# A change to a kernel

A Trainium2 kernel in Tile. Each change is traced through the code before it is run; then its result is given, and at the end why.

## The inputs

From the reference program:

~~~python
D_MODEL = 1024
BATCH = 1
SEQ = 256
DEPTH = 2
N_MIXERS = 2
N_CONV_LAYERS = (DEPTH + 1) // 2
N_ATTN_LAYERS = DEPTH // 2
D_FF = 2816
CONV_WIDTH = 31
N_HEADS = 16
HEAD_DIM = D_MODEL // N_HEADS
D_ATTN = N_HEADS * HEAD_DIM
BLOCK_Q = 128
RMS_EPS = 1e-6
LN_EPS = 1e-5
_first_inputs = first_inputs
_narrow_inputs = first_inputs
DEPTH_2 = 1
MLA_HEADS = 8
MLA_NOPE = 128
MLA_ROPE = 64
MLA_V = 128
Q_LORA = 384
KV_LORA = 256
MOBA_HEADS = 8
MOBA_HD = 128
MOBA_BLOCK = 256
MOBA_TOPK = 3
MOBA_QCHUNK = 32
Q_BLOCK = 128
CONV_W = 3
ROPE_THETA = 10000.0
EPS = 1e-6
NEG = -1e30
N_BRANCH = 2
OFF_QLAT = 0
OFF_KVLAT = OFF_QLAT + Q_LORA
OFF_KPE = OFF_KVLAT + KV_LORA
OFF_MOBA = OFF_KPE + MLA_ROPE
OFF_GATE = OFF_MOBA + 3 * MOBA_HEADS * MOBA_HD
IN_COLS = OFF_GATE + N_BRANCH * D_MODEL
F32 = jnp.float32
DEPTH_3 = 1
ATT_HEADS = 8
ATT_HEAD_DIM = 64
ATT_QK_WIDTH = ATT_HEADS * 2 * ATT_HEAD_DIM
ATT_V_WIDTH = ATT_HEADS * 2 * ATT_HEAD_DIM
SSD_EXPAND = 2
SSD_HEAD_DIM = 64
def setup_inputs(seed=0):
    out = dict(first_inputs(seed))
    for name, value in second_inputs(seed + 1).items():
        if name != "x":
            out[name + "_2"] = value
    for name, value in third_inputs(seed + 2).items():
        if name != "x":
            out[name + "_3"] = value
    return out
def setup_inputs(seed=0):
    import zlib
    import numpy as np
    out = dict(_drawn_inputs(seed))
    spreads = {}
    factors = {'attn_norm_2': 8.0,
     'b_gate_2': 8.0,
     'q_norm_2': 8.0,
     'w_uq_2': 8.0,
     'kv_norm_2': 8.0,
     'w_o_mla_2': 2.685,
     'w_o_moba_2': 2.929,
     'ffn_norm_2': 8.0,
     'conv_b_2': 8.0,
     'conv_b_3': 3.359,
     'ssd_norm_w_3': 3.728,
     'lambda_q1_3': 3.079,
     'lambda_k1_3': 3.336,
     'lambda_q2_3': 3.204,
     'lambda_k2_3': 5.418,
     'subln_w_3': 8.0,
     'norm_ffn_w_3': 2.777,
     'b_group_router_3': 5.216,
     'b_expert_router_3': 8.0,
     'final_norm_w_3': 2.75}
    for name, (base, spread) in spreads.items():
        noise = np.random.default_rng([zlib.crc32(name.encode()), seed]).standard_normal(out[name].shape)
        drawn = base * np.exp(spread * noise) if base else spread * noise
        out[name] = jnp.asarray(drawn.astype(out[name].dtype))
    for name, factor in factors.items():
        out[name] = (out[name] * factor).astype(out[name].dtype)
    return out
~~~

## The kernel

This version passes the check below. Parts that the changes do not touch are left out, as marked.

~~~python
# ... lines 1 to 6 stand in the diff
from concourse import mybir
from concourse.bass import ds
F = mybir.dt.float32
R32 = mybir.dt.float32r
I32 = mybir.dt.int32
AF = mybir.ActivationFunctionType
OP = mybir.AluOpType
AX = mybir.AxisListType
ET = mybir.EngineType
PSUM = bass.MemoryType.PSUM
P = 128
T = 256
# ... lines 19 to 25 stand in the diff
SUB = 1024
UNITS = 24
NT = 10
NA = 7
NPE = (8, 10, 12, 12, 14, 14, 18, 28)
HF = 2
LAG3 = 0
LATE = 4
WHOLE = ("up2", "wo1", "pw2", "bssd", "in2b", "omla", "out2")
NUB = 4
WV = (2, 6, 9, 11, 13)
LAGS = 1
# ... lines 38 to 43 stand in the diff
    pieces, c = [], 0
    if kp < kc:
        for c in range(0, len(sizes), 2):
            for k in range(0, kc, kp):
                pieces += [(c, c + 1, k, k + kp), (c + 1, c + 2, k, k + kp)]
        return pieces
    for n in sizes:
        pieces.append((c, c + n, 0, kc))
        c += n
    return pieces
def _pack_lin(w, cols, sizes, kp):
# ... lines 55 to 57 left out
    for c0, c1, k0, k1 in pieces:
        idx = np.concatenate(cols[c0:c1])
        blk = w[k0 * P:k1 * P][:, idx].reshape(k1 - k0, P, c1 - c0, P)
        parts.append(blk.transpose(1, 2, 0, 3).reshape(-1))
# ... lines 62 to 75 left out
def _plan():
# ... lines 77 to 84 left out
    sq = dict(kc=8, cols=_chunks(8), sizes=k8(8), kp=8)
# ... lines 86 to 120 left out
PCOLS = {}
def _param_cols(i=None):
    spec = []
    def add(name, n, f=None):
# ... lines 125 to 193 left out
RC = {}
# ... lines 195 to 207 left out
        RC[n] = (off, a.shape[1])
        off += a.shape[1]
    return np.ascontiguousarray(np.concatenate([a for _, a in parts], 1).astype(np.float32))
def prepare(i):
# ... lines 212 to 258 left out
    wr = np.concatenate([i["w_group_router_3"][0], i["w_expert_router_3"][0]], 1)
# ... lines 260 to 265 left out
ALL = ("b1_0_ffn0", "b1_0_mix", "b1_0_ffn1", "b1_1_ffn0", "b1_1_mix", "b1_1_ffn1",
       "b2_attn", "b2_ffn", "b3_mix", "moe")
def run(gen):
    for _ in gen:
        pass
def weave(n, first, second, fill, per, lag=1):
    got = []
    for i in range(n + lag):
        if i < n:
            got.append(first(i))
        if i >= lag:
            second(i - lag, got[i - lag])
        for _ in range(per):
            next(fill, None)
def newton(nc, v, y, t):
    nc.vector.tensor_scalar(out=y.bitcast(I32), in0=v.bitcast(I32), scalar1=1, scalar2=None,
                            op0=OP.logical_shift_right)
    nc.vector.tensor_scalar(out=y.bitcast(I32), in0=y.bitcast(I32), scalar1=-1.0, scalar2=1597463007.0,
                            op0=OP.mult, op1=OP.add)
    for _ in range(3):
        nc.vector.tensor_tensor(out=t, in0=y, in1=y, op=OP.mult)
        nc.vector.scalar_tensor_tensor(out=t, in0=t, scalar=-0.5, in1=v, op0=OP.mult, op1=OP.mult)
        nc.vector.scalar_tensor_tensor(out=y, in0=t, scalar=1.5, in1=y, op0=OP.add, op1=OP.mult)
# ... lines 289 to 294 stand in the diff
    def nm(self, s):
        self.n += 1
        return f"{s}_{self.n}"
    def tl(self, pool, shape, tag, dt=F, bufs=None):
        kw = {} if bufs is None else dict(bufs=bufs)
        return pool.tile(shape, dt, tag=tag, name=self.nm(tag), **kw)
    def chunks(self, n):
        us = [self.tl(self.up, [P, 4, T], "u") for _ in range((n + 3) // 4)]
        return [us[c // 4][:, c % 4] for c in range(n)]
    def tokens(self):
        return [self.tl(self.up, [P, D], "u") for _ in range(2)]
    def sm(self, tag, shape=(P, T), bufs=None, dt=F):
        return self.tl(self.sp, list(shape), tag, dt, bufs)
    def pa(self):
        return self.tl(self.pp, [P, 512], "pa", bufs=NPA)
    def pl(self):
        return self.tl(self.pp, [P, 512], "pl", bufs=8 - NPA)
    def col(self, name, j=0, n=1):
        o = PCOLS[name][0] + j
        return self.pc[:, o:o + n]
    def cst(self, name, a=0, b=None):
        o, n = CC[name]
        return _const(self.cc, self.cz, o + a, o + (n if b is None else b))
    def load_split(self, dram, off, blocks, width=P):
        nc = self.nc
        L = blocks * width
        raw = self.tl(self.wp, [P, SLOT], "raw", bufs=3)
# ... lines 322 to 324 left out
        tiles = []
        for a in range(0, blocks, per):
            n = min(per, blocks - a) * width
            wh = self.tl(self.wp, [P, SUB], "wh", R32)
            wl = self.tl(self.wp, [P, SUB], "wl", R32)
            src = raw[:, a * width:a * width + n]
            nc.scalar.activation(wh[:, :n], src, AF.Copy)
            nc.vector.tensor_tensor(out=wl[:, :n], in0=src, in1=wh[:, :n].bitcast(F), op=OP.subtract)
            tiles.append((wh, wl))
        def get(i):
            wh, wl = tiles[i // per]
# ... lines 336 to 342 stand in the diff
        pack = name not in WHOLE
        off = 0
        todo = []
        for c0, c1, k0, k1 in _lin_pieces(kc, s["sizes"], s["kp"]):
            n = (c1 - c0) * (k1 - k0)
            if c0 >= c_from and (c_to is None or c0 < c_to):
                todo.append((c0, c1, k0, k1, off))
# ... lines 350 to 353 left out
        def load():
            if len(got) < len(todo):
                c0, c1, k0, k1, off = todo[len(got)]
                got.append(self.load_split(self.ap["w_" + name], off, (c1 - c0) * (k1 - k0)))
                self.unhook()
        def mm(c, k, get, c0, k0, k1):
            wh, wl = get((c - c0) * (k1 - k0) + k - k0)
            x = xk(k)
            if one:
                st = k == 0 and not (pack and (c - c_from) % 2)
                nc.tensor.matmul(ps[c], lhsT=wh, rhs=x[:, :T], start=st, stop=False, skip_group_check=True)
# ... lines 365 to 377 left out
        if wide:
            for _ in range(wide):
                load()
            head, todo = todo[:wide], todo[wide:]
# ... lines 382 to 387 left out
            for c0, c1, *_ in head:
                epi([(c, ps.pop(c)) for c in range(c0, c1)])
            del got[:]
            yield
        for i, (c0, c1, k0, k1, off) in enumerate(todo):
            while len(got) <= i + AHEAD:
                n = len(got)
                load()
                if len(got) == n:
                    break
            get = got[i]
            for c in range(c0, c1):
                if k0 == 0:
# ... lines 401 to 406 stand in the diff
    def linear_tok(self, name, xk, epi):
        nc = self.nc
        kc, ncols, kp, N = TOK[name]
        dram = self.ap["w_" + name]
        off = 0
        for g in range(N // ncols):
            pt = [self.pl(), self.pl()]
            for k0 in range(0, kc, kp):
                get = self.load_split(dram, off, kp, ncols)
                off += P * kp * ncols
                for k in range(k0, k0 + kp):
                    wh, wl = get(k - k0)
                    x = xk(k)
# ... lines 420 to 430 left out
    def t(self):
        return self.sm("t", bufs=NT)
# ... lines 433 to 435 left out
    def evac(self, pss, outs, rb=None):
# ... lines 437 to 447 left out
    def resid2(self, scale):
        nc = self.nc
        def epi(items):
# ... lines 451 to 458 left out
    def resid(self, scale, bias=None):
        nc = self.nc
        def epi(items):
            for c, p in items:
                if bias is not None:
                    t = self.t()
                    nc.scalar.activation(t, p, AF.Identity, scale=scale, bias=self.col(bias, c))
                    nc.vector.tensor_tensor(out=self.x[:, c], in0=self.x[:, c], in1=t, op=OP.add)
                else:
                    nc.vector.scalar_tensor_tensor(out=self.x[:, c], in0=p, scalar=scale, in1=self.x[:, c],
                                                   op0=OP.mult, op1=OP.add)
        return epi
    def split(self, src, dst, scale=None):
        nc = self.nc
        hi, lo = dst[:, :T], dst[:, T:2 * T]
# ... lines 474 to 480 left out
    def split_units(self, n):
        us = [self.tl(self.up, [P, 2, 2 * T], "u", R32) for _ in range((n + 1) // 2)]
# ... lines 483 to 492 left out
            nc.tensor.matmul(ps, lhsT=self.cst("ones"), rhs=q, start=k == 0, stop=k == len(srcs) - 1)
# ... lines 494 to 558 left out
            nc.tensor.matmul(ps[:, t:t + 1], lhsT=r[:, t * P:(t + 1) * P], rhs=self.cst("ident", 0, 1),
                             start=t == 0, stop=True, skip_group_check=True)
        nc.vector.tensor_copy(rc, ps[:, 0:2])
        return rc
    def tok_epi(self, v, rc=None):
        nc = self.nc
        def epi(g, t, ps):
# ... lines 566 to 571 left out
    def ffn(self, l, j):
        nc = self.nc
        xk, r = self.scaled(f"g{l}{2 * j}")
        hs = self.split_units(22)
        def epi(items):
# ... lines 577 to 584 left out
    def conv_module(self):
        nc = self.nc
        xk, r = self.scaled("g01")
# ... lines 588 to 592 left out
        sb = self.sm("sb", (P, 1), 1)
        nc.vector.tensor_reduce(out=sb, in_=self.col("b_dw", 0, 7), axis=AX.X, op=OP.add)
        pb = self.pa()[:, 0:1]
        nc.tensor.matmul(pb, lhsT=self.cst("ones"), rhs=sb, start=True, stop=True)
# ... lines 597 to 615 left out
                nc.tensor.matmul(pm, lhsT=self.cst("ones"), rhs=y[j], start=j == 0, stop=j == 6)
        def epi(items):
# ... lines 618 to 628 left out
        nc.scalar.activation(shift, pm, AF.Identity, scale=1.0 / n7, bias=sb)
        taps(7)
        sums = self.pa()
        one = self.cst("ones", 0, 1)
# ... lines 633 to 640 left out
        for t in range(2):
            nc.tensor.matmul(sums[:, 2 + t:3 + t], lhsT=y[7][:, t * P:(t + 1) * P], rhs=one, start=False, stop=True,
                             skip_group_check=True)
        ln = self.sm("ln", (P, 10), 1)
        mu, m2, v, r2, tmp = (ln[:, 2 * a:2 * a + 2] for a in range(5))
# ... lines 646 to 661 left out
    def stick(self):
        nc = self.nc
        xk, r = self.scaled("g11")
# ... lines 665 to 670 left out
        def epi(items):
# ... lines 672 to 722 left out
    def softmax(self, parts, scale):
# ... lines 724 to 726 left out
        for i, (qa, ka) in enumerate(parts):
            nc.tensor.matmul(ps[:, 0:P], lhsT=qa[:, 0:P], rhs=ka[:, 0:P], start=i == 0, stop=i == n - 1,
                             skip_group_check=True)
            nc.tensor.matmul(ps[:, P:384], lhsT=qa[:, P:T], rhs=ka, start=False, stop=i == n - 1,
                             skip_group_check=True)
        s = self.sm("a384", (P, 384), NA)
        nc.vector.scalar_tensor_tensor(out=s, in0=ps[:, :384], scalar=-scale, in1=self.cst("big"), op0=OP.mult,
                                       op1=OP.add)
# ... lines 735 to 747 left out
            nc.tensor.transpose(pt[:, b * P:(b + 1) * P], s[:, b * P:(b + 1) * P], self.cst("ident"))
# ... lines 749 to 757 left out
    def attend(self, s, v, h, dst):
# ... lines 759 to 761 left out
        nc.tensor.matmul(pv, lhsT=v[0][:, h * P:(h + 1) * P], rhs=st[:, 0:T], start=True, stop=True,
                         skip_group_check=True)
        nc.tensor.matmul(pv[:, P:T], lhsT=v[1][:, h * P:(h + 1) * P], rhs=st[:, T:384], start=False, stop=True,
                         skip_group_check=True)
        self.split(pv, dst)
    def second_attn(self):
        nc = self.nc
        rt = self.chunks(4)
        for a in range(4):
            nc.scalar.dma_start(rt[a], self.ap["rope2"][:, a * T:(a + 1) * T])
        xk, r, _, finish = self.renormed("fg1", "an2")
# ... lines 773 to 790 left out
        for _ in range(PRE2):
# ... lines 792 to 816 left out
        ga = self.chunks(8)
        gb = self.chunks(8)
# ... lines 819 to 821 left out
        yb = self.split_units(8)
        def head_b(h):
            return self.weights([(qb[h], kb[h])], 128 ** -0.5)
        fill = chain(fill, self.gated("omla", ya, ga), self.gates("in2g", xk, gb, bias, 8, r))
        weave(8, head_b, lambda h, s: self.attend(s, vb, h, yb(h)), fill, 1)
        finish()
        run(fill)
        self.merge(ga, "omoba", yb, gb, "out2")
    def gates(self, name, xk, dst, bias, c0, r=None):
        nc = self.nc
        def epi(items):
            ts = [dst[c - c0] for c, _ in items]
            if r is not None:
                self.evac([p for _, p in items], ts, r)
            for t, (c, p) in zip(ts, items):
                kw = {} if bias is None else dict(bias=bias(c))
                nc.scalar.activation(t, p if r is None else t, AF.Tanh, scale=0.5, **kw)
        return self.linear(name, xk, epi, c0, c0 + 8)
    def gated(self, name, y, g):
        nc = self.nc
        def epi(items):
# ... lines 843 to 849 stand in the diff
            ts = [self.t() for _ in items]
            for t, (c, p) in zip(ts, items):
                nc.vector.scalar_tensor_tensor(out=t, in0=gb[c], scalar=1.0, in1=p, op0=OP.add, op1=OP.mult)
            for t, (c, _) in zip(ts, items):
                nc.vector.tensor_tensor(out=t, in0=t, in1=ga[c], op=OP.add)
# ... lines 855 to 861 stand in the diff
        for u in us:
            nc.gpsimd.memset(u[:, :pad], 0.0)
        return us
    def short_conv(self, us, taps, cw, cb, stride, cs, outs):
        nc = self.nc
        for u, c, o in zip(us, cs, outs):
            nc.scalar.activation(o, u[:, 0:T], AF.Identity, scale=self.col(cw, c), bias=self.col(cb, c))
        for q in range(1, taps):
            for u, c, o in zip(us, cs, outs):
                nc.vector.scalar_tensor_tensor(out=o, in0=u[:, q:q + T], scalar=self.col(cw, q * stride + c), in1=o,
                                               op0=OP.mult, op1=OP.add)
    def second_ffn(self):
# ... lines 874 to 877 left out
        def epi(items):
            j = items[0][0] // 2
            us = [ub[(2 * j) % NUB], ub[(2 * j + 1) % NUB]]
            for u, (_, p) in zip(us, items):
# ... lines 882 to 888 left out
        for i, _ in enumerate(self.linear("down2", hs, self.resid2(1.0), one=False)):
# ... lines 890 to 918 left out
    def third_mix(self):
# ... lines 920 to 937 left out
        for _ in range(2):
# ... lines 939 to 954 left out
        xk = self.normed(r, g12)
# ... lines 956 to 970 left out
        nc.scalar.activation(e, e, AF.Exp, scale=-1.0)
# ... lines 972 to 997 left out
        pn = self.pa()
        for t in range(2):
            nc.tensor.transpose(pn[:, 32 * t:32 * t + 32], cs[0:32, t * P:(t + 1) * P], self.cst("ident", 0, 32)[0:32])
# ... lines 1001 to 1006 left out
        ss = self.sm("ss", (P, 2, 8), 1)
# ... lines 1008 to 1020 left out
        def head2(h, s0):
# ... lines 1022 to 1024 left out
            nc.tensor.matmul(pv[:, 0:P], lhsT=st[:, 0:P], rhs=v[0][:, hs], start=True, stop=True,
                             skip_group_check=True)
            nc.tensor.matmul(pv[:, P:T], lhsT=st[:, P:T], rhs=v[0][:, hs], start=False, stop=False,
                             skip_group_check=True)
            nc.tensor.matmul(pv[:, P:T], lhsT=st[:, T:384], rhs=v[1][:, hs], start=False, stop=True,
                             skip_group_check=True)
# ... lines 1031 to 1034 left out
        ga = self.chunks(8)
        xc = self.chunks(32)
        ub = self.conv_bufs(3)
        def epi_x(items):
            cs = [c for c, _ in items]
            us = [ub[c % NUB] for c in cs]
# ... lines 1041 to 1063 left out
                nc.tensor.transpose(pt[:, t * P:(t + 1) * P], a, self.cst("ident"))
            self.split(pt[:, :T], ats(h), sub8)
        run(fill)
        gb = self.chunks(8)
# ... lines 1068 to 1095 left out
        def half(i):
            g = i // 2
            if i % 2 == 0:
                next(zp)
                pc = self.pa()
                nc.tensor.matmul(pc[:, P:384], lhsT=Bm[g][:, 0:P], rhs=Cm[g], start=True, stop=True,
                                 skip_group_check=True)
                nc.tensor.matmul(pc[:, 0:P], lhsT=Bm[g][:, P:T], rhs=Cm[g][:, P:T], start=False, stop=True,
                                 skip_group_check=True)
# ... lines 1105 to 1108 left out
            for hh in range(2):
                h = 2 * i + hh
                sg = sg2[:, hh * T:(hh + 1) * T]
                nc.tensor.matmul(sg, lhsT=sel[:, h:h + 1].to_broadcast([64, P]), rhs=hl, start=hh == 0, stop=True,
                                 skip_group_check=True)
# ... lines 1114 to 1122 left out
        def half2(i, ws):
            g = i // 2
            py = self.pa()[:, :T]
            for hh, w in enumerate(ws):
                h = 2 * i + hh
                b = 64 * hh
                nc.tensor.matmul(py[b:b + 64, :], lhsT=xdt(0, h), rhs=w[:, P:384], start=True, stop=False,
                                 skip_group_check=True)
                nc.tensor.matmul(py[b:b + 64, P:T], lhsT=xdt(1, h), rhs=w[:, 0:P], start=False, stop=True,
                                 skip_group_check=True)
# ... lines 1133 to 1135 left out
            sq = self.t()
# ... lines 1137 to 1148 left out
        for i in range(16 + LAGS):
            if i < 16:
                got.append(half(i))
            if i > LAGS:
                half3(i - LAGS - 1, sqs[i - LAGS - 1])
            if i >= LAGS:
                sqs.append(half2(i - LAGS, got[i - LAGS]))
            if i in WV:
                next(fill)
# ... lines 1158 to 1161 left out
        self.route_consts()
        run(fill)
        ys = self.split_units(16)
        for g in range(8):
            pr = self.pa()[:, :T]
            for t in range(2):
                nc.tensor.matmul(pr[:, t * P:(t + 1) * P], lhsT=r8[:, 8 * t + g:8 * t + g + 1].to_broadcast([P, P]),
                                 rhs=self.cst("ident"), start=t == 0, stop=True, skip_group_check=True)
            for c in (2 * g, 2 * g + 1):
# ... lines 1171 to 1177 stand in the diff
        nc.scalar.dma_start(self.rcn[:, :sum(n for _, n in RC.values())], self.ap["rconst"])
# ... lines 1179 to 1219 stand in the diff
        w8 = lambda: self.t()[:, :16].rearrange("p (t e) -> p t e", t=2)
        def first_max(vals, n, rev, oh, m, tmp):
            V.tensor_reduce(out=m, in_=vals, axis=AX.X, op=OP.max)
            V.tensor_tensor(out=tmp, in0=vals, in1=b2(m, n), op=OP.is_equal)
            V.tensor_tensor(out=tmp, in0=tmp, in1=rev.unsqueeze(1).to_broadcast([P, 2, n]), op=OP.mult)
            sm = self.t()[:, :2]
            V.tensor_reduce(out=sm, in_=tmp, axis=AX.X, op=OP.max)
            V.tensor_tensor(out=oh, in0=tmp, in1=b2(sm, n), op=OP.is_equal)
        gl, el = lg[:, :, 0:8], lg[:, :, 8:72]
        oh8, gm = w8(), tile1("gm", [P, 2])
        first_max(gl, 8, rk("rev8"), oh8, gm, w8())
        V.tensor_scalar(out=oh8, in0=oh8, scalar1=1.0, scalar2=1e30, op0=OP.subtract, op1=OP.mult)
        ml = w64()
        for t in range(2):
            V.tensor_tensor(out=ml[:, t].rearrange("p (g e) -> p g e", g=8),
                            in0=el[:, t].rearrange("p (g e) -> p g e", g=8),
                            in1=oh8[:, t].unsqueeze(2).to_broadcast([P, 8, 8]), op=OP.add)
        oa, ob, ca = (tile1(n, [P, 2, 64]) for n in ("oa", "ob", "ca"))
        m1, m2 = tile1("m1", [P, 2]), tile1("m2", [P, 2])
        first_max(ml, 64, rk("rev64"), oa, m1, w64())
        V.scalar_tensor_tensor(out=ml, in0=oa, scalar=-3e30, in1=ml, op0=OP.mult, op1=OP.add)
        first_max(ml, 64, rk("rev64"), ob, m2, w64())
        V.tensor_tensor(out=ca, in0=oa, in1=ob, op=OP.add)
        pc = self.pa()
        for t in range(2):
# ... lines 1245 to 1258 stand in the diff
        V.tensor_reduce(out=rank, in_=gt, axis=AX.X, op=OP.add)
        V.tensor_scalar(out=oi[:, 0:NBLK], in0=rk("jmap", p=64), scalar1=rank, scalar2=None, op0=OP.is_equal)
        pf = self.pa()
# ... lines 1262 to 1270 stand in the diff
        V.tensor_tensor(out=cn[:, 2:3], in0=cn[:, 0:1], in1=cn[:, 1:2], op=OP.add)
        po = self.pa()[0:1, 0:NBLK]
        nc.tensor.matmul(po, lhsT=cn[:, 1:2], rhs=oi[:, 0:NBLK], start=True, stop=True)
        fo = self.t()[0:1, 0:NBLK]
        V.tensor_tensor(out=fo, in0=po, in1=rk("smap", p=1), op=OP.add)
        io = tile1("io", [1, NBLK], I32)
        V.tensor_scalar(out=io, in0=fo, scalar1=512.0, scalar2=None, op0=OP.min)
        pw = tile1("pw", [P, 4, 2])
        pt = self.pa()
        for t in range(2):
            nc.tensor.matmul(pt[:, t * 64:t * 64 + 64], lhsT=rk("slt"), rhs=ca[:, t], start=t == 0, stop=True,
                             skip_group_check=True)
        nc.tensor.matmul(pt[:, 64:128], lhsT=self.cst("ones"), rhs=ca[:, 0], start=False, stop=True,
                         skip_group_check=True)
        st = self.t()[:, 0:64]
        px = self.pa()[:, 0:64]
        nc.tensor.matmul(px, lhsT=cn[:, 0:1].to_broadcast([64, P]), rhs=rk("slt64", 0, 64, 64), start=True, stop=True)
        S.copy(st, px)
        pm = w64()
        V.tensor_tensor(out=pm, in0=pt[:, 0:128].rearrange("p (t e) -> p t e", t=2),
                        in1=st.unsqueeze(1).to_broadcast([P, 2, 64]), op=OP.add)
        for j, o in enumerate((oa, ob)):
# ... lines 1293 to 1295 left out
        ss = self.cz[:, 0:1024].bitcast(R32).rearrange("p (t c) -> p t c", t=2)
        for t in range(2):
            V.tensor_scalar(out=ss[:, t], in0=rk("slot512"), scalar1=pw[:, 0, t:t + 1], scalar2=None, op0=OP.is_equal)
            V.scalar_tensor_tensor(out=ss[:, t], in0=rk("slot512"), scalar=pw[:, 1, t:t + 1],
                                   in1=ss[:, t].bitcast(F), op0=OP.is_equal, op1=OP.add)
        t8 = w8()
        V.tensor_tensor(out=t8, in0=gl, in1=b2(gm, 8), op=OP.subtract)
        S.activation(t8, t8, AF.Exp)
        gs, e2 = tile1("gs", [P, 2]), tile1("e2", [P, 2])
        V.tensor_reduce(out=gs, in_=t8, axis=AX.X, op=OP.add)
        V.tensor_tensor(out=e2, in0=m2, in1=m1, op=OP.subtract)
        S.activation(e2, e2, AF.Exp)
        V.scalar_tensor_tensor(out=gs, in0=e2, scalar=1.0, in1=gs, op0=OP.add, op1=OP.mult)
        V.reciprocal(pw[:, 2], gs)
        V.tensor_tensor(out=pw[:, 3], in0=pw[:, 2], in1=e2, op=OP.mult)
        cp, cv = tile1("cp", [P, NBLK]), self.t()[:, 0:NBLK]
        pb, pe = self.pa()[:, 0:NBLK], self.pa()[:, 0:NBLK]
        nc.tensor.matmul(pb, lhsT=cn[:, 1:2].to_broadcast([64, P]), rhs=oi[:, 0:NBLK], start=True, stop=True)
        nc.tensor.matmul(pe, lhsT=cn[:, 2:3].to_broadcast([64, P]), rhs=oi[:, 0:NBLK], start=True, stop=True)
        V.scalar_tensor_tensor(out=cp, in0=pb, scalar=rk("pmod"), in1=rk("smap"), op0=OP.add, op1=OP.add)
        V.tensor_tensor(out=cv, in0=cp, in1=pe, op=OP.is_lt)
        V.scalar_tensor_tensor(out=cp, in0=cp, scalar=1.0, in1=cv, op0=OP.add, op1=OP.mult)
# ... lines 1318 to 1324 stand in the diff
    _consts()
    _router_consts()
    nc = tc.nc
    with ExitStack() as top:
        keep = top.enter_context(tc.tile_pool(name="keep", bufs=1))
        x = keep.tile([P, 8, T], F, name="x")
        o, e = CC["negl"][0], CC["inv3"][0]
        w = sum(n for _, n in CC.values())
# ... lines 1333 to 1338 stand in the diff
            cp = ctx.enter_context(tc.tile_pool(name="cp", bufs=1))
            m.pc = cp.tile([P, PCOLS["_total"][0]], F, name="pc")
            nc.sync.dma_start(m.pc, ap["pcols"])
            for k in (0, 4):
                nc.sync.dma_start(x[:, k:k + 4], ap["xT"][:, k:k + 4])
            nc.scalar.dma_start(cc[:, 0:o], ap["consts"][:, 0:o])
            nc.scalar.dma_start(cc[:, o:], ap["consts"][:, e:])
# ... lines 1346 to 1359 stand in the diff
            nc.sync.dma_start(out, x)
def run_stage(m, s):
    if s == "b1_0_mix":
        m.conv_module()
    elif s == "b1_1_mix":
# ... lines 1365 to 1371 left out
    elif s == "b3_mix":
        m.third_mix()
    else:
        raise ValueError(s)
NSLOT = 9
# ... lines 1377 to 1413 stand in the diff
        pt = ps.tile([P, 512], F, name="pt")
        py = ps.tile([P, 512], F, name="py")
        px = ps.tile([P, 512], F, name="px")
        kb = lambda name: sb.tile([P, T], F, name=name, tag="kb", bufs=4)
        kb2 = lambda name, dt=F: sb.tile([P, 512], dt, name=name, tag="kb2", bufs=4)
        xs = tile1("xs", [P, 8, 576])
        xe = [tile1(f"xe{j}", [P, 8, 64]) for j in range(2)]
        s, h, hT = kb2("s"), kb2("h"), tile1("hT", [P, 4, 64])
        yy, cw, cw2 = kb2("yy"), kb("cw"), kb("cw2")
        xkp = tc.tile_pool(name="xk", bufs=1)
        xk = xkp.__enter__().tile([P, 2, 2, D], R32, name="xk")
        for t_ in range(2):
            for d in range(2):
                p = po[t_ * 2 + d]
                for i in range(4):
                    nc.tensor.matmul(p[:, i * P:(i + 1) * P], lhsT=x[:, 4 * d + i, t_ * P:(t_ + 1) * P],
                                     rhs=cst("ident"), start=i == 0, stop=True, skip_group_check=True)
                hi, lo = (xk[:, t_, i, d * 512:(d + 1) * 512] for i in range(2))
                S.activation(hi, p, AF.Copy, scale=r[:, t_:t_ + 1])
                V.scalar_tensor_tensor(out=lo, in0=p, scalar=r[:, t_:t_ + 1], in1=hi.bitcast(F), op0=OP.mult,
                                       op1=OP.subtract)
        V.memset(xs[:, :, 512:576], 0.0)
        for k in range(8):
            p = (py, pgu, pt)[k % 3]
            for t_ in range(2):
                for i in range(2):
                    nc.tensor.matmul(p, lhsT=xk[:, t_, i, k * P:(k + 1) * P], rhs=ss[:, t_], start=t_ + i == 0,
                                     stop=t_ + i == 2)
# ... lines 1442 to 1448 stand in the diff
            nc.gpsimd.tensor_copy(dst, xs[:, :, ds(o, 64)])
        window(0, xe[0])
        for j in range(4):
            p = (py, pt)[j // 2]
            for t_ in range(2):
                dg = kb(f"dg{j}{t_}")[:, :P]
                V.tensor_scalar(out=dg, in0=cst("ident"), scalar1=pw[:, j, t_:t_ + 1], scalar2=None, op0=OP.mult)
                o = (j % 2) * T + t_ * P
                nc.tensor.matmul(p[:, o:o + P], lhsT=cst("ones"), rhs=dg, start=o == 0, stop=True,
                                 skip_group_check=True)
            if j % 2:
                V.tensor_copy(bc[:, j - 1:j + 1], p.rearrange("p (a b) -> p a b", a=2))
        def combine(t_):
            for dh in range(2):
# ... lines 1463 to 1473 stand in the diff
            S.activation(s[64:128], pgu[0:64], AF.Silu)
            V.tensor_tensor(out=h[64:128], in0=s[64:128], in1=pgu[64:128], op=OP.mult)
            for k in range(4):
                nc.tensor.transpose(pt[:, k * 64:(k + 1) * 64], h[64:128, k * P:(k + 1) * P],
                                    cst("ident", 64, 128)[64:128])
            if pending:
                combine(1)
            V.scalar_tensor_tensor(out=cw2, in0=bc[:, 0], scalar=cp[:, b:b + 1], in1=bc[:, 2], op0=OP.is_equal,
                                   op1=OP.mult)
            V.scalar_tensor_tensor(out=cw, in0=bc[:, 1], scalar=cp[:, b:b + 1], in1=bc[:, 3], op0=OP.is_equal,
                                   op1=OP.mult)
# ... lines 1485 to 1493 stand in the diff
            load(j + 2)
            if j + 1 < NEXP:
                window(j + 1, xe[(j + 1) % 2])
# ... lines 1497 to 1503 stand in the diff
        body(1)
        with ExitStack() as nest:
            for j in range(2, NEXP):
                nest.enter_context(tc.If(n1 > j))
# ... lines 1508 to 1530 stand in the diff
                else:
                    V.tensor_scalar(out=a, in0=a, scalar1=c, scalar2=None, op0=OP.mult)
                    nc.sync.dma_start(out[t_ * P:(t_ + 1) * P, o], a)
def kernel(**inputs):
    import concourse.bacc as _bacc
    from concourse.bass_utils import run_bass_kernel_spmd as _run
# ... lines 1537 to 1540 left out
    out = nc.dram_tensor("y", (T, D), F, kind="ExternalOutput").ap()
# ... lines 1542 to 1544 left out
    return r.results[0]["y"].reshape(1, T, D)
~~~

## The check

Each version is built for the chip and then run in the instruction-level simulator with its race detector on. The run must end, and the outputs must be finite and agree with the reference within bounds. A version can fail by a data race, a semaphore race, a deadlock, NaN or inf, wrong values, a read of memory that it has not written, or a refusal by the build. The simulator fills memory that was never written with NaN and refuses most reads of bytes that still belong to an earlier tile. Tile gives a tile its slot at its first write; tiles of one tag take their slots in the order in which the code first writes them, while other ready work may be reordered; a deadlock over slots is found when the kernel is built.

## Change 1, to the kernel above

~~~diff
--- before.py
+++ after.py
@@ -1,6 +1,6 @@
 import math
 from contextlib import ExitStack
-from itertools import chain
+from itertools import chain, repeat
 import numpy as np
 import concourse.bass as bass
 import concourse.tile as tile
@@ -19,7 +19,7 @@
 D = 1024
 DFF = 2816
 NEXP = 64
-NSUB = (7, 3, 2)
+NSUB = (9, 5, 4)
 BLOCKS = [(j, 0) for j in range(NEXP)] + [(j, s + 1) for s, n in enumerate(NSUB) for j in range(n)]
 NBLK = len(BLOCKS)
 SLOT = 2048
@@ -38,6 +38,7 @@
 NPA = 4
 AHEAD = 0
 PRE2 = 4
+WAIT = 18
 def _chunks(n):
     return [np.arange(i * P, (i + 1) * P) for i in range(n)]
 def _lin_pieces(kc, sizes, kp):
@@ -289,6 +290,8 @@
 class Main:
     tabs = None
     hook = None
+    rt = None
+    rcn = None
     def __init__(self, tc, ap, ctx):
         self.tc, self.nc, self.ap, self.ctx = tc, tc.nc, ap, ctx
         self.n = 0
@@ -336,7 +339,7 @@
             o = (i % per) * width
             return wh[:, o:o + width], wl[:, o:o + width]
         return get
-    def linear(self, name, xk, epi, c_from=0, c_to=None, wide=0, one=True):
+    def linear(self, name, xk, epi, c_from=0, c_to=None, wide=0, one=True, among=None):
         nc = self.nc
         s = LIN[name]
         kc = s["kc"]
@@ -401,6 +404,8 @@
                     ps[c] = bank(c)
                 for k in range(k0, k1):
                     mm(c, k, get, c0, k0, k1)
+                    if among:
+                        next(among, None)
             if k1 == kc:
                 epi([(c, ps.pop(c)) for c in range(c0, c1)])
             yield
@@ -843,7 +848,7 @@
             for c, p in items:
                 nc.vector.scalar_tensor_tensor(out=g[c], in0=g[c], scalar=1.0, in1=p, op0=OP.add, op1=OP.mult)
         return self.linear(name, y, epi)
-    def merge(self, ga, wb, yb, gb, wo):
+    def merge(self, ga, wb, yb, gb, wo, among=None):
         nc = self.nc
         ms = self.split_units(8)
         def epi(items):
@@ -855,7 +860,7 @@
             for t, (c, _) in zip(ts, items):
                 self.split(t, ms(c), 0.5)
         run(self.linear(wb, yb, epi))
-        run(self.linear(wo, ms, self.resid(1.0)))
+        run(self.linear(wo, ms, self.resid(1.0), among=among))
     def conv_bufs(self, pad):
         nc = self.nc
         us = [self.sm("ub", (P, 30 + T), NUB) for _ in range(NUB)]
@@ -1171,7 +1176,7 @@
                 xx = xc[c]
                 nc.vector.tensor_tensor(out=xx, in0=pr, in1=xx, op=OP.mult)
                 self.split(xx, ys(c), self.col("snw", c))
-        self.merge(ga, "bssd", ys, gb, "out3")
+        self.merge(ga, "bssd", ys, gb, "out3", chain(repeat(None, WAIT), self.foresee()) if self.rt else None)
     def route_consts(self):
         nc = self.nc
         self.rcn = self.tl(self.up, [P, D], "u")
@@ -1179,41 +1184,100 @@
         self.wrb = self.tl(self.up, [P, D], "u")
         nc.scalar.dma_start(self.wrb[:, :576].rearrange("p (k e) -> p k e", k=8), self.ap["wr"])
         nc.scalar.dma_start(self.wrb[:, 576:648], self.ap["rows3"][:, 64:136].to_broadcast([P, 72]))
-    def route(self, rt):
+    def rk(self, name, a=0, b=None, p=P):
+        o, n = RC[name]
+        return self.rcn[:p, o + a:o + (n if b is None else b)]
+    def logits(self, k):
+        nc = self.nc
+        xg = self.t()
+        nc.scalar.activation(xg, self.x[:, k], AF.Copy, scale=self.col("nf3", k))
+        for t in range(2):
+            nc.tensor.matmul(self.pls[:, 72 * t:72 * t + 72], lhsT=xg[:, t * P:(t + 1) * P],
+                             rhs=self.wrb[:, 72 * k:72 * k + 72], start=k + t == 0, stop=k in (1, 7),
+                             skip_group_check=True)
+    def foresee(self):
+        nc = self.nc
+        V = nc.vector
+        rk = self.rk
+        self.pls = self.pa()[:, 0:144]
+        b2 = lambda a, n: a.unsqueeze(2).to_broadcast([P, 2, n])
+        for k in range(2):
+            self.logits(k)
+        yield
+        lg = self.pls.rearrange("p (t e) -> p t e", t=2)
+        m, oh = self.t()[:, :2], self.t()[:, :16].rearrange("p (t e) -> p t e", t=2)
+        V.tensor_reduce(out=m, in_=lg[:, :, 0:8], axis=AX.X, op=OP.max)
+        V.tensor_tensor(out=oh, in0=lg[:, :, 0:8], in1=b2(m, 8), op=OP.is_equal)
+        V.tensor_scalar(out=oh, in0=oh, scalar1=1.0, scalar2=1e30, op0=OP.subtract, op1=OP.mult)
+        ml = self.t()[:, :P].rearrange("p (t e) -> p t e", t=2)
+        for t in range(2):
+            V.tensor_tensor(out=ml[:, t].rearrange("p (g e) -> p g e", g=8),
+                            in0=lg[:, t, 8:72].rearrange("p (g e) -> p g e", g=8),
+                            in1=oh[:, t].unsqueeze(2).to_broadcast([P, 8, 8]), op=OP.add)
+        V.tensor_reduce(out=m, in_=ml, axis=AX.X, op=OP.max)
+        V.tensor_tensor(out=ml, in0=ml, in1=b2(m, 64), op=OP.is_equal)
+        yield from repeat(None, 6)
+        pc = self.pa()
+        for t in range(2):
+            nc.tensor.matmul(pc[0:64, 0:1], lhsT=ml[:, t], rhs=self.cst("ones", 0, 1), start=t == 0, stop=t == 1)
+        key = self.t()[0:64, 0:1]
+        V.scalar_tensor_tensor(out=key, in0=pc[0:64, 0:1], scalar=64.0, in1=rk("pmod", p=64), op0=OP.mult,
+                               op1=OP.subtract)
+        yield
+        yield
+        pk = self.pa()[0:64, 0:64]
+        nc.tensor.matmul(pk, lhsT=key.to_broadcast([64, 64]), rhs=self.cst("ident", 0, 64)[0:64], start=True, stop=True)
+        gt, rank, of = self.t()[0:64, 0:64], self.t()[0:64, 0:1], self.t()[0:64, 0:2]
+        V.tensor_scalar(out=gt, in0=pk, scalar1=key, scalar2=None, op0=OP.is_gt)
+        V.tensor_reduce(out=rank, in_=gt, axis=AX.X, op=OP.add)
+        V.tensor_scalar(out=of, in0=rk("jmap", 0, 2, 64), scalar1=rank, scalar2=None, op0=OP.is_equal)
+        yield
+        yield
+        pf = self.pa()
+        nc.tensor.matmul(pf[0:1, 0:2], lhsT=rk("pmod", p=64), rhs=of, start=True, stop=True)
+        it = self.rt.tile([1, 2], I32, name="it2")
+        V.tensor_copy(it, pf[0:1, 0:2])
+        self.ahead, self.kahead = (self.rt.tile([64, 1], F, name=n) for n in ("ahead", "kahead"))
+        V.tensor_scalar(out=of, in0=of, scalar1=1024.0, scalar2=None, op0=OP.mult)
+        V.scalar_tensor_tensor(out=self.ahead, in0=of[:, 0:1], scalar=2.0, in1=of[:, 1:2], op0=OP.mult, op1=OP.add)
+        V.scalar_tensor_tensor(out=self.kahead, in0=self.ahead, scalar=64.0, in1=rk("pmod", p=64), op0=OP.mult,
+                               op1=OP.subtract)
+        self.ring = []
+        for j in range(2):
+            e = nc.values_load(it[0:1, j:j + 1], engines=[ET.SP], min_val=0, max_val=NEXP - 1,
+                               skip_runtime_bounds_check_because="the expert of a one-hot column")
+            for i in range(3):
+                us = [self.tl(self.up, [P, D], "u") for _ in range(4)]
+                for q, u in enumerate(us):
+                    o = i * 4096 + q * D
+                    nc.sync.dma_start(u, self.ap["wexp"][ds(e, 1), :, o:o + D].rearrange("o p l -> p (o l)"))
+                self.ring.append(us)
+    def route(self):
         nc = self.nc
         V, S = nc.vector, nc.scalar
-        if not hasattr(self, "rcn"):
-            self.route_consts()
-        rcn, wrb = self.rcn, self.wrb
-        wr = wrb[:, :576].rearrange("p (k e) -> p k e", k=8)
-        rb = wrb[:, 576:648]
-        def rk(name, a=0, b=None, p=P):
-            o, n = RC[name]
-            return rcn[:p, o + a:o + (n if b is None else b)]
+        rt = self.rt
+        rk = self.rk
+        rb = self.wrb[:, 576:648]
         tile1 = lambda name, shape, dt=F: rt.tile(shape, dt, name=name)
-        pls = [self.pa() for _ in range(2)]
-        pss = [self.pa() for _ in range(2)]
-        qs = self.chunks(16)
+        pls = self.pls
+        q = None
+        pss = self.pa()
         for k in range(8):
-            q, xg = qs[2 * k], qs[2 * k + 1]
+            q, q0 = self.t(), q
             S.activation(q, self.x[:, k], AF.Square)
             if k:
-                V.tensor_tensor(out=q, in0=q, in1=qs[2 * k - 2], op=OP.add)
-            S.activation(xg, self.x[:, k], AF.Copy, scale=self.col("nf3", k))
-            for t in range(2):
-                nc.tensor.matmul(pls[t][:, 0:72], lhsT=xg[:, t * P:(t + 1) * P], rhs=wr[:, k], start=k == 0,
-                                 stop=k == 7)
+                V.tensor_tensor(out=q, in0=q, in1=q0, op=OP.add)
+            if k > 1:
+                self.logits(k)
         for t in range(2):
-            nc.tensor.matmul(pss[t][:, 0:1], lhsT=q[:, t * P:(t + 1) * P], rhs=self.cst("ones", 0, 1), start=True,
-                             stop=True)
+            nc.tensor.matmul(pss[:, t:t + 1], lhsT=q[:, t * P:(t + 1) * P], rhs=self.cst("ones", 0, 1), start=t == 0,
+                             stop=True, skip_group_check=True)
         r, v, t2 = tile1("r3", [P, 2]), tile1("v3", [P, 2]), tile1("t3", [P, 2])
-        for t in range(2):
-            V.tensor_scalar(out=v[:, t:t + 1], in0=pss[t][:, 0:1], scalar1=1.0 / D, scalar2=1e-6, op0=OP.mult,
-                            op1=OP.add)
+        V.tensor_scalar(out=v, in0=pss[:, 0:2], scalar1=1.0 / D, scalar2=1e-6, op0=OP.mult, op1=OP.add)
         newton(nc, v, r, t2)
         lg = tile1("lg", [P, 2, 72])
         for t in range(2):
-            V.scalar_tensor_tensor(out=lg[:, t], in0=pls[t][:, 0:72], scalar=r[:, t:t + 1], in1=rb, op0=OP.mult,
+            V.scalar_tensor_tensor(out=lg[:, t], in0=pls[:, 72 * t:72 * t + 72], scalar=r[:, t:t + 1], in1=rb, op0=OP.mult,
                                    op1=OP.add)
         b2 = lambda a, n: a.unsqueeze(2).to_broadcast([P, 2, n])
         w64 = lambda: self.t()[:, :P].rearrange("p (t e) -> p t e", t=2)
@@ -1245,14 +1309,15 @@
             nc.tensor.matmul(pc[0:64, 0:1], lhsT=ca[:, t], rhs=self.cst("ones", 0, 1), start=t == 0, stop=t == 1)
         cn = tile1("cn", [64, 4])
         key = self.t()[0:64, 0:1]
-        V.scalar_tensor_tensor(out=key, in0=pc[0:64, 0:1], scalar=64.0, in1=rk("pmod", p=64), op0=OP.mult,
-                               op1=OP.subtract)
+        V.scalar_tensor_tensor(out=key, in0=pc[0:64, 0:1], scalar=64.0, in1=self.kahead, op0=OP.mult, op1=OP.add)
         pk = self.pa()[0:64, 0:64]
         nc.tensor.matmul(pk, lhsT=key.to_broadcast([64, 64]), rhs=self.cst("ident", 0, 64)[0:64], start=True, stop=True)
         V.tensor_copy(cn[:, 0:1], pc[0:64, 0:1])
+        ca2 = self.t()[0:64, 0:1]
+        V.tensor_tensor(out=ca2, in0=cn[:, 0:1], in1=self.ahead, op=OP.add)
         V.tensor_copy(cn[:, 3:4], rk("pmod", p=64))
         oi = tile1("oi", [64, NBLK + 4])
-        V.tensor_scalar(out=oi[:, NBLK:], in0=rk("x64", 0, 4, 64), scalar1=cn[:, 0:1], scalar2=None, op0=OP.is_lt)
+        V.tensor_scalar(out=oi[:, NBLK:], in0=rk("x64", 0, 4, 64), scalar1=ca2, scalar2=None, op0=OP.is_lt)
         gt = self.t()[0:64, 0:64]
         V.tensor_scalar(out=gt, in0=pk, scalar1=key, scalar2=None, op0=OP.is_gt)
         rank = self.t()[0:64, 0:1]
@@ -1262,9 +1327,10 @@
         nc.tensor.matmul(pf[0:1, 0:NEXP], lhsT=cn[:, 3:4], rhs=oi[:, 0:NEXP], start=True, stop=True)
         pn = self.pa()
         nc.tensor.matmul(pn[0:1, 0:4], lhsT=self.cst("ones", 0, 1)[0:64], rhs=oi[:, NBLK:], start=True, stop=True)
-        it = tile1("it", [1, NEXP + 4], I32)
+        nc.tensor.matmul(pn[0:1, 4:6], lhsT=cn[:, 0:1], rhs=oi[:, 0:2], start=False, stop=True, skip_group_check=True)
+        it = tile1("it", [1, NEXP + 6], I32)
         V.tensor_copy(it[:, 0:NEXP], pf[0:1, 0:NEXP])
-        V.tensor_copy(it[:, NEXP:], pn[0:1, 0:4])
+        V.tensor_copy(it[:, NEXP:], pn[0:1, 0:6])
         pp = self.pa()
         nc.tensor.matmul(pp[0:64, 0:1], lhsT=rk("slt64", 0, 64, 64), rhs=cn[:, 0:1], start=True, stop=True)
         V.tensor_copy(cn[:, 1:2], pp[0:64, 0:1])
@@ -1318,7 +1384,7 @@
         V.tensor_scalar(out=cp, in0=cp, scalar1=-1.0, scalar2=None, op0=OP.add)
         nf3 = tile1("nf3", [P, 8])
         V.tensor_copy(nf3, self.col("nf3", 0, 8))
-        self.routed = dict(r=r, it=it, io=io, pw=pw, ss=ss, cp=cp, nf3=nf3)
+        self.routed = dict(r=r, it=it, io=io, pw=pw, ss=ss, cp=cp, nf3=nf3, ring=self.ring)
 def build(tc, ap, out, stages=ALL, dump=False):
     _plan()
     _param_cols()
@@ -1333,6 +1399,7 @@
         cc = keep.tile([P, o + w - e], F, name="cc")
         cz = keep.tile([P, e - o], F, name="cz")
         rts = top.enter_context(tc.tile_pool(name="rt", bufs=1))
+        up = top.enter_context(tc.tile_pool(name="up", bufs=UNITS, side="right"))
         with ExitStack() as ctx:
             m = Main(tc, ap, ctx)
             m.x, m.cc, m.cz = x, cc, cz
@@ -1346,14 +1413,19 @@
             nc.gpsimd.tensor_copy(cz[:, 0:1].bitcast(R32), x[:, 7, 0:1])
             tc.keep_in_program_order(nc.gpsimd.dma_start(cz.bitcast(R32), ap["consts"][:, o:e]))
             m.wp = ctx.enter_context(tc.tile_pool(name="wp", bufs=4))
-            m.up = ctx.enter_context(tc.tile_pool(name="up", bufs=UNITS))
+            m.up = up
             m.sp = ctx.enter_context(tc.tile_pool(name="sp", bufs=2))
             m.pp = ctx.enter_context(tc.tile_pool(name="pp", bufs=8, space=PSUM))
+            if "moe" in stages:
+                m.rt = rts
             for s in stages:
                 if s != "moe":
                     run_stage(m, s)
             if "moe" in stages:
-                m.route(rts)
+                if not m.rcn:
+                    m.route_consts()
+                    run(m.foresee())
+                m.route()
         if "moe" in stages:
             moe(tc, ap, x, cc, cz, m.routed, out)
         else:
@@ -1377,37 +1449,39 @@
 def moe(tc, ap, x, cc, cz, g, out):
     nc = tc.nc
     V, S = nc.vector, nc.scalar
-    r, it, io, pw, ss, cp, nf3 = (g[n] for n in ("r", "it", "io", "pw", "ss", "cp", "nf3"))
+    r, it, io, pw, ss, cp, nf3, ring = (g[n] for n in ("r", "it", "io", "pw", "ss", "cp", "nf3", "ring"))
     with ExitStack() as ctx:
         early = ctx.enter_context(tc.tile_pool(name="early", bufs=1))
         bc = early.tile([P, 4, T], F, name="bc")
         xe2 = early.tile([P, 8, 64], F, name="xe2")
         first = ctx.enter_context(tc.tile_pool(name="first", bufs=1))
-        ring = [first.tile([P, 4096], F, name=f"ring{j}") for j in range(3)]
+        big = [first.tile([P, 4096], F, name=f"ring{j}") for j in range(6, NSLOT - 1)]
         sb = ctx.enter_context(tc.tile_pool(name="moe", bufs=1))
         ps = ctx.enter_context(tc.tile_pool(name="moep", bufs=1, space=PSUM))
         ctx.enter_context(tc.manual_schedule())
         def cst(name, a=0, b=None):
             o, n = CC[name]
             return _const(cc, cz, o + a, o + (n if b is None else b))
-        ring += [sb.tile([P, 4096], F, name=f"ring{j}") for j in range(3, NSLOT - 1)]
+        ring = [[(u, 0) for u in us] for us in ring] + [[(b, q * D) for q in range(4)] for b in big]
         wx = ap["wexp"]
         def load(j):
             if j >= NEXP:
                 return
             e = nc.values_load(it[0:1, j:j + 1], engines=[ET.SP], min_val=0, max_val=NEXP - 1,
                                skip_runtime_bounds_check_because="the expert of a one-hot column")
-            kw = dict(cond=n1 > j) if j > 1 else {}
             for i in range(3):
-                nc.sync.dma_start(ring[(3 * j + i) % NSLOT],
-                                  wx[ds(e, 1), :, i * 4096:(i + 1) * 4096].rearrange("o p l -> p (o l)"), **kw)
-        n1 = None
-        load(0)
-        load(1)
+                slot = ring[(3 * j + i) % NSLOT]
+                w = D if slot[0][0] is not slot[1][0] else 4096
+                for o in range(0, 4096, w):
+                    nc.sync.dma_start(slot[o // D][0][:, :w],
+                                      wx[ds(e, 1), :, i * 4096 + o:i * 4096 + o + w].rearrange("o p l -> p (o l)"),
+                                      cond=n1 > j)
         n1, n2, n3, n4 = (nc.values_load(it[0:1, NEXP + i:NEXP + i + 1], min_val=lo, max_val=hi,
                                          skip_runtime_bounds_check_because="256 tokens with two experts each")
-                          for i, (lo, hi) in enumerate(((2, NEXP), (0, NSUB[0]), (0, NSUB[1]), (0, NSUB[2]))))
+                          for i, (lo, hi) in enumerate(((2, NEXP), (2, NSUB[0]), (2, NSUB[1]), (2, NSUB[2]))))
         more = (n2, n3, n4)
+        c01 = [nc.values_load(it[0:1, NEXP + 4 + j:NEXP + 5 + j], min_val=0, max_val=T,
+                              skip_runtime_bounds_check_because="an expert's tokens") for j in range(2)]
         tile1 = lambda name, shape, dt=F: sb.tile(shape, dt, name=name)
         po = [ps.tile([P, 512], F, name=f"po{j}") for j in range(4)]
         pgu = ps.tile([P, 512], F, name="pgu")
@@ -1442,7 +1516,8 @@
             S.activation(xs[:, k, 0:512], p, AF.Copy, scale=nf3[:, k:k + 1])
         xkp.__exit__(None, None, None)
         last = ctx.enter_context(tc.tile_pool(name="last", bufs=1))
-        ring.append(last.tile([P, 4096], F, name=f"ring{NSLOT - 1}"))
+        big = last.tile([P, 4096], F, name=f"ring{NSLOT - 1}")
+        ring.append([(big, q * D) for q in range(4)])
         def window(b, dst):
             o = nc.values_load(io[0:1, b:b + 1], engines=[ET.Pool], min_val=0, max_val=512,
                                skip_runtime_bounds_check_because="at most 512")
@@ -1463,11 +1538,13 @@
                 nc.tensor.matmul(po[t_ * 2 + dh], lhsT=cw[64 * dh:64 * dh + 64, t_ * P:(t_ + 1) * P],
                                  rhs=yy[64 * dh:64 * dh + 64, :], start=False, stop=True, skip_group_check=True)
         def block(j, b, xj, pending):
-            wg, wu, wd = [ring[(3 * j + i) % NSLOT] for i in range(3)]
+            def w(i, o):
+                u, a = ring[(3 * j + i) % NSLOT][o // D]
+                return u[:, a + o % D:a + o % D + 512]
             for k in range(8):
-                nc.tensor.matmul(pgu[0:64], lhsT=xj[:, k], rhs=wg[:, k * 512:(k + 1) * 512], start=k == 0,
+                nc.tensor.matmul(pgu[0:64], lhsT=xj[:, k], rhs=w(0, k * 512), start=k == 0,
                                  stop=k == 7)
-                nc.tensor.matmul(pgu[64:128], lhsT=xj[:, k], rhs=wu[:, k * 512:(k + 1) * 512], start=k == 0,
+                nc.tensor.matmul(pgu[64:128], lhsT=xj[:, k], rhs=w(1, k * 512), start=k == 0,
                                  stop=k == 7)
             if pending:
                 combine(0)
@@ -1485,9 +1562,9 @@
             V.tensor_tensor(out=cw, in0=cw, in1=cw2, op=OP.add)
             S.copy(hT, pt[:, :T].rearrange("p (k e) -> p k e", k=4))
             for k in range(4):
-                nc.tensor.matmul(py[0:64], lhsT=hT[:, k], rhs=wd[:, k * 1024:k * 1024 + 512], start=k == 0,
+                nc.tensor.matmul(py[0:64], lhsT=hT[:, k], rhs=w(2, k * 1024), start=k == 0,
                                  stop=k == 3)
-                nc.tensor.matmul(py[64:128], lhsT=hT[:, k], rhs=wd[:, k * 1024 + 512:k * 1024 + 1024], start=k == 0,
+                nc.tensor.matmul(py[64:128], lhsT=hT[:, k], rhs=w(2, k * 1024 + 512), start=k == 0,
                                  stop=k == 3)
             S.copy(yy, py)
         def body(j):
@@ -1497,7 +1574,7 @@
             subs = [(s_, b) for b, (j_, s_) in enumerate(BLOCKS) if j_ == j and s_]
             block(j, j, xe[j % 2], j > 0)
             for s_, b in subs:
-                with tc.If(more[s_ - 1] > j):
+                with tc.If(c01[j] > 64 * s_ if j < 2 else more[s_ - 1] > j):
                     window(b, xe2)
                     block(j, b, xe2, True)
         body(0)
@@ -1508,23 +1585,22 @@
                 body(j)
         for t_ in range(2):
             combine(t_)
-        fr = ring[0][:, :D]
-        y = ring[2].rearrange("p (t d) -> p t d", t=4)
+        fr, junk, *y = (u for u, _ in ring[0])
         nc.sync.dma_start(fr, ap["fin3"].to_broadcast([P, D]))
         sq, v, r2, t2 = tile1("sq", [P, 4]), tile1("fv", [P, 2]), tile1("r2", [P, 2]), tile1("t2", [P, 2])
         for t_ in range(2):
             for dh in range(2):
                 p = po[t_ * 2 + dh]
-                S.activation(ring[1][:, :512], p, AF.Square, accum_out=sq[:, 2 * t_ + dh:2 * t_ + dh + 1])
+                S.activation(junk[:, :512], p, AF.Square, accum_out=sq[:, 2 * t_ + dh:2 * t_ + dh + 1])
                 o = slice(dh * 512, dh * 512 + 512)
-                V.tensor_tensor(out=y[:, t_, o], in0=p, in1=fr[:, o], op=OP.mult)
+                V.tensor_tensor(out=y[t_][:, o], in0=p, in1=fr[:, o], op=OP.mult)
         V.tensor_tensor(out=v, in0=sq[:, 0:4:2], in1=sq[:, 1:4:2], op=OP.add)
         V.tensor_scalar(out=v, in0=v, scalar1=1.0 / D, scalar2=1e-6, op0=OP.mult, op1=OP.add)
         newton(nc, v, r2, t2)
         for t_ in range(2):
             for dh in range(2):
                 o = slice(dh * 512, dh * 512 + 512)
-                a, c = y[:, t_, o], r2[:, t_:t_ + 1]
+                a, c = y[t_][:, o], r2[:, t_:t_ + 1]
                 if dh:
                     S.activation(a, a, AF.Copy, scale=c)
                     nc.scalar.dma_start(out[t_ * P:(t_ + 1) * P, o], a)
~~~

### Trace

1. The hunks, in order.
- Constants: `NSUB = (9, 5, 4)` makes NBLK 64+18 = 82; `WAIT = 18`.
- `Main` gains `rt`, `rcn`.
- `linear` calls `next(among, None)` after each `mm`; `merge` passes `among` to the `wo` linear.
- `third_mix` passes `chain(repeat(None, WAIT), self.foresee())` into "out3".
- New `rk`, `logits`, `foresee`: `self.pls` is a "pa" tile, with `pc`, `pk`, `pf` also "pa"; several "t" tiles; 24 "u" tiles loaded from `wexp`.
- `route`: logits k = 2..7 add into `self.pls`; one `pss`; `q` from tag "t"; `key` uses `kahead`; `ca2`; extra matmul `pn[0:1, 4:6]`; `it` grows to NEXP+6.
- `build`: pool "up" moves to `top`, `side="right"`.
- `moe`: ring slots 0..5 are "u" tiles, 6 and 7 in `first`, 8 in `last`; `c01`; new `If` condition; final tiles from `ring[0]`.

2. How many "u" tiles does `foresee` take? `for j in range(2)`, `for i in range(3)`, `us = [self.tl(self.up, [P, D], "u") for _ in range(4)]`: 2·3·4 = 24. The pool is `tc.tile_pool(name="up", bufs=UNITS, ...)` with `UNITS = 24`. These tiles go to `moe` as `ring=self.ring` and are read there by `block`, so all 24 slots end up held by ring tiles until the kernel's end. Every other "u" tile must be released before the last of them is written.

3. Which other "u" tiles live at that point? `ms = self.split_units(8)` is 4 tiles, read by the remaining "out3" matmuls. `self.rcn` and `self.wrb` are `self.tl(self.up, [P, D], "u")` in `route_consts`. `ga`, `gb`, `xc`, `ys` are finished after "bssd". So 18 ring tiles find slots early, 4 wait for "out3" to end, 1 waits for `wrb` (last read in `V.scalar_tensor_tensor(out=lg..., in1=rb)`), 1 waits for `rcn` (last read `rk("smap")` late in `route`).

4. Do those releases depend on the blocked ring DMAs? The readers are in `route`. `route` no longer allocates `qs = self.chunks(16)`, so it takes no "u" slot. It reads `self.x`, which needs "out3" finished, and "out3" needs its weights from `load_split`. The DMA line of `load_split` (322 to 324) is left out. If it issues on `nc.sync`, the 24 ring DMAs stand earlier in code than the later weight loads, but they are a different tag ("u" against "raw"), and other ready work may be reordered, so a ring DMA without a slot does not block them at scheduling time. The "u" tag alone gives no cycle.

5. When does `foresee` start? `sq` has `kc=8`, so each output chunk gives 8 `next` calls; that "out3" uses this plan is in lines left out. Calls 1..18 consume `repeat`. Call 19 follows c = 2, k = 2. `SLOT = 2048` holds 16 blocks, two chunks of kc 8 per piece, so `epi` for chunks 0 and 1 was issued after call 16. `logits(0)`, `logits(1)` read `self.x[:, 0]`, `self.x[:, 1]` after their residual update. `foresee` has yields 1+6+2+2 = 11, so its tail runs at call 30, inside 64, and `self.ahead`, `self.kahead`, `self.ring` are set before `route`.

6. PSUM tag "pa", `NPA = 4`. `self.pls` is first written at call 19 and last read at `lg` in `route`, so it holds one slot. `bank(c)` is left out; `WHOLE` lacks "out3", so `pack` is true and chunks 2 and 3 share a bank. Live during the piece: `pls` and one of `pc`, `pk`, `pf`, each consumed before the next. At most 2 slots, and each release depends only on earlier instructions. In `route`, `pls` and `pss` are 2, down from 4.

7. Accumulation in `pls`. `start=k + t == 0` marks only (k=0, t=0). The Trainium skill, "PSUM — Partial Sum Buffer", states that the first flag clears the written-bits of the bank, that later groups in disjoint columns overwrite at first write, and that a synchronised mid-group read is allowed. Columns 0:72 and 72:144 are disjoint. The tile keeps its own bank, so no other `start` clears it between k=1 and k=2. `stop` at k=1 leaves bits set, so k=2..7 add. The VectorE reads in `foresee` precede k=2 as write-after-read on one tile. `lg[:, :, 0:8]` has one PSUM input per instruction.

8. Tag "t", `NT = 10`. In `route`, each k takes `q` and `xg`; `q0` dies at the add, `xg` at its two matmuls. In `foresee`, `ml`, `key`, `gt`, `rank`, `of` are short-lived; `resid(1.0)` without bias takes none. `key`, `ca2`, `gt`, `rank` in `route` add one live tile.

9. Forced ranks. `of[e, j] = (jmap[j] == rank[e])` for columns 0..1; `BLOCKS` gives j = 0, 1. Keys `64·count − e` are distinct, so ranks are a permutation. `ahead` = 2048 for rank 0, 1024 for rank 1, else 0. `kahead = 64·ahead − e`. In `route`, keys reach 64·(2048+256) = 147456, exact in fp32; unforced keys are at most 16384, below 65536−63. The forced experts take ranks 0 and 1 in the order of the prefetch, matching ring slots 0..2 and 3..5.

10. Counts. `ca2 = count + ahead` exceeds every `x64` threshold, so n1..n4 each include the two forced experts: minimum 2, as declared. At most 512/65 = 7, 512/129 = 3, 2 others, giving 9, 5, 4. For j ≥ 2 ranks fall by true count, so `more[s_-1] > j` holds exactly for heavy experts. For j < 2, `c01[j]` comes from `pn[0:1, 4:6]` = Σ count·onehot, with `start=False` onto columns cleared by the preceding `start=True` matmul, so it overwrites. A forced expert with zero tokens gets `cv` = 0 and `cp` = −1, contributing nothing. `pb`, `pe`, `po` are 82 columns, within a bank and T.

11. `moe` ring. `load(2)` at body 0 targets slots 6, 7, 8 with `w = 4096`, `slot[0][0][:, :4096]`. `load(3)` at body 1 targets slots 0..2 with `w = D`, after block 0's reads in code order. `w(0, 3584)`: q = 3, `a + 512 : a + 1024`. `w(2, 3584)` likewise in range. In the tail `fr`, `junk`, `y[0]`, `y[1]` are four separate tiles, each written before it is read.

12. Space per partition. Main phase: same pools plus three padded tiles in "rt". Moe phase: ring was 9×16 KiB; it is now 96 KiB in "up" plus 48 KiB, the same 144 KiB. While `xk` lives, 8 slots are resident in both versions. `oi`, `io`, `cp` grow by under 100 bytes each.

13. Cross-phase access. Ring DMAs issued outside `tc.manual_schedule()` write tiles that TensorE reads inside it. Pool "up" stays open in `top`, and these are tracked tiles like `it` and `cp`. The handling inside `manual_schedule` is builder behaviour and is not judged.

14. Weighing. No printed line gives a certain fault. The riskiest new access is the last ring DMA, which needs the slot of `rcn`; it is closed because `route` allocates no "u" tile and reads no ring tile. A slot deadlock through the unseen weight-load queue remains the leading possibility, lack of space next. The forecast is that the version passes.

Verdict before the run: it passes the check (chance of passing: 62 in 100).

### Result

The version passed the check.

## Why change 1 passed

A near version deadlocked:

~~~text
DeadlockException: Deadlock detected!
Tile u_3557_21020 (needed by I-21024, InstDMACopy from kernel.py::1254) is waiting for a slot of tag 'u' of pool 'up' (bufs=24); all of that tag's slots are held by u_3413_20032, u_3414_20034, u_3521_20897, u_3536_20976, u_3537_20977, u_3538_20978, u_3539_20979, u_3540_20984, u_3541_20985, u_3542_20986, u_3543_20987, u_3544_20992, u_3545_20993, u_3546_20994, u_3547_20995, u_3548_21003, u_3549_21004, u_3550_21005, u_3551_21006, u_3552_21011, u_3553_21012, u_3554_21013, u_3555_21014, u_3556_21019.
If the tiles on a line above must be live at the same time, raise bufs= for their tag or give some of them another tag.
[cut]
~~~

From that version to this one:

~~~diff
--- before.py
+++ after.py
@@ -1190,5 +1190,5 @@
     def logits(self, k):
         nc = self.nc
-        xg = self.qs[2 * k + 1]
+        xg = self.t()
         nc.scalar.activation(xg, self.x[:, k], AF.Copy, scale=self.col("nf3", k))
         for t in range(2):
@@ -1200,5 +1200,4 @@
         V = nc.vector
         rk = self.rk
-        self.qs = self.chunks(16)
         self.pls = self.pa()[:, 0:144]
         b2 = lambda a, n: a.unsqueeze(2).to_broadcast([P, 2, n])
@@ -1261,11 +1260,12 @@
         rb = self.wrb[:, 576:648]
         tile1 = lambda name, shape, dt=F: rt.tile(shape, dt, name=name)
-        qs, pls = self.qs, self.pls
+        pls = self.pls
+        q = None
         pss = self.pa()
         for k in range(8):
-            q = qs[2 * k]
+            q, q0 = self.t(), q
             S.activation(q, self.x[:, k], AF.Square)
             if k:
-                V.tensor_tensor(out=q, in0=q, in1=qs[2 * k - 2], op=OP.add)
+                V.tensor_tensor(out=q, in0=q, in1=q0, op=OP.add)
             if k > 1:
                 self.logits(k)
~~~

The tightest place is tag "u". `foresee` takes 2·3·4 = 24 tiles from a pool with `bufs=UNITS`, `UNITS = 24`, and `moe` reads them last. The code sets the rule: every other "u" tile must be released without needing a "u" slot that comes after the ring in write order. `ms` (4 tiles) meets it, since its remaining readers are the "out3" matmuls. `rcn` and `wrb` meet it because `route` and `logits` take scratch from tag "t": `q, q0 = self.t(), q` and `xg = self.t()`.

The near version had `self.qs = self.chunks(16)`, four "u" tiles of four chunks each. `foresee` writes `qs[1]` and `qs[3]`, both in the first tile. The other three are first written in `route` (`q = qs[2 * k]`, k = 2, 4, 6), so they queue behind all 24 ring tiles. The logits for those k must precede the last reads of `wrb` and `rcn`, so neither is released.

The message agrees. It lists 24 holders: 21 tiles from u_3536 to u_3556, plus u_3413, u_3414 (likely `rcn`, `wrb`) and u_3521 (likely the first `qs` tile). u_3557, an InstDMACopy, is likely the 22nd ring tile. The simulator pass says nothing about a chip run.

The trace in hindsight. Step 4 decided it: "`route` no longer allocates `qs = self.chunks(16)`, so it takes no "u" slot"; step 3's count 18+4+1+1 = 24 holds. Step 11's timing ("`load(2)` at body 0", "`load(3)` at body 1") holds: the printed line `load(j + 2)` directly precedes `if j + 1 < NEXP` in `body`. Step 8 is false in one detail: "In `route`, each k takes `q` and `xg`" fails for k = 0 and 1, where `if k > 1:` skips `self.logits(k)` because `foresee` has already run it; this only lowers the use of tag "t" in `route`. Steps 4, 5 and 6 rested on left-out lines (the queue in `load_split`, the "out3" plan, `bank(c)`), steps 9 and 10 on unprinted `jmap` and `x64`. The pass settles, for build and simulator, the doubts about the weight-load queue, space and `tc.manual_schedule()`.

To carry over. When a prefetch takes every slot of a pool tag and holds them until a later phase, list each other tile of that tag by its first write and last read. None may be first written after the prefetch on the path that frees the remaining slots.
